# A change to a kernel

A Trainium2 kernel in raw Bass. Each change is traced through the code before it is run; then its result is given, and at the end why.

## The inputs

From the reference program:

~~~python
D_MODEL = 1024
BATCH = 1
SEQ = 512
DEPTH = 2
GRID_W = 64
CTX_LEN = 256
HEAD_DIM = 64
ROPE_BASE = 10000.0
NORM_EPS = 1e-6
BLOCK = 128
A_HEADS = 8
A_KV_HEADS = 2
A_GROUP = A_HEADS // A_KV_HEADS
A_WINDOW = 128
A_WIDTH = A_HEADS * HEAD_DIM
A_KV_WIDTH = A_KV_HEADS * HEAD_DIM
B_INNER = D_MODEL
B_HEAD_DIM = 64
B_HEADS = B_INNER // B_HEAD_DIM
B_GROUPS = 2
B_HPG = B_HEADS // B_GROUPS
B_STATE = 128
B_CONV = 5
B_CHUNK = 128
B_XBC = B_INNER + 2 * B_GROUPS * B_STATE
C_HEADS = D_MODEL // (2 * HEAD_DIM)
C_VDIM = 2 * HEAD_DIM
C_WIDTH = C_HEADS * C_VDIM
EVEN_SPLITS = (A_WIDTH, A_KV_WIDTH, A_KV_WIDTH, A_WIDTH, B_INNER, B_XBC, 2 * B_HEADS)
EVEN_IN = A_WIDTH + A_KV_WIDTH + A_KV_WIDTH + A_WIDTH + B_INNER + B_XBC + 2 * B_HEADS
EVEN_MIX = A_WIDTH + B_INNER
ODD_IN = 4 * C_WIDTH
N_EVEN = (DEPTH + 1) // 2
N_ODD = DEPTH // 2
kernel_name = 'hybrid_swa_ssd_diffattn_prefix_trunk'
~~~

The reference program's inputs, by name, type and shape:

~~~text
x: float32 [1, 512, 1024]
c: float32 [1, 1024]
ctx: float32 [1, 256, 1024]
c_ctx: float32 [1024]
mod_w: float32 [2, 1024, 3072]
mod_b: float32 [2, 3072]
norm_w: float32 [2, 1024]
ev_w_in: float32 [1, 1024, 3872]
ev_w_out: float32 [1, 1536, 1024]
ev_q_norm: float32 [1, 64]
ev_k_norm: float32 [1, 64]
ev_sink: float32 [1, 8]
ev_conv_w: float32 [1, 5, 1536]
ev_conv_b: float32 [1, 1536]
ev_dt_bias: float32 [1, 2, 16]
ev_a_log: float32 [1, 2, 16]
ev_d_skip: float32 [1, 16]
ev_ssm_norm: float32 [1, 1024]
od_w_in: float32 [1, 1024, 4096]
od_w_out: float32 [1, 1024, 1024]
od_q_norm: float32 [1, 64]
od_k_norm: float32 [1, 64]
od_lambda: float32 [1, 4, 64]
od_head_norm: float32 [1, 128]
~~~

## The kernel

This version passes the check below. Parts that the changes do not touch are left out, as marked.

~~~python
from contextlib import ExitStack
import math
import numpy as np
import concourse.bass as bass
from concourse import mybir
P = 128
D = 1024
KD = D // P
SEQ, CTX = 512, 256
NX, NC = SEQ // P, CTX // P
NT = NX + NC
TOK = SEQ + CTX
HD = 64
SLAB = 512
RING = 3
EPS = 1e-6
GRID_W = 64
ROPE_BASE = 10000.0
A_HEADS, A_KV = 8, 2
A_GROUP = A_HEADS // A_KV
A_W = A_HEADS * HD
A_KVW = A_KV * HD
B_HEADS, B_G, B_N = 16, 2, 128
B_INNER = D
TAPS = 5
XBC = B_INNER + 2 * B_G * B_N
FT = XBC // P
COL_Q, COL_K = 0, A_W
COL_V = COL_K + A_KVW
COL_GA = COL_V + A_KVW
COL_Z = COL_GA + A_W
COL_XBC = COL_Z + B_INNER
COL_DT = COL_XBC + XBC
KVDT = 2 * A_KVW + 2 * B_HEADS
EVEN_MIX = A_W + B_INNER
KM = EVEN_MIX // P
C_HEADS, C_V = 8, 128
LAMBDA_INIT = 0.8 - 0.6 * math.exp(-0.3)
SCALE = HD ** -0.5
NEG = -1e30
F32 = mybir.dt.float32
BF16 = mybir.dt.bfloat16
ALU = mybir.AluOpType
ACT = mybir.ActivationFunctionType
AXX = mybir.AxisListType.X
ROW_C, ROW_CC, ROW_NORM, ROW_MODB = 0, 8, 16, 32
ROWS1 = 64
ROW_TAP, ROW_CONVB, ROW_SSM, ROW_HEAD = 0, TAPS * FT, TAPS * FT + FT, TAPS * FT + FT + KD
ROWS2 = ROW_HEAD + 1
SEGS = (("x", 0, SEQ, NX), ("c", SEQ, CTX, NC))
STEPS = [(1, 5), (1, 4), (1, 3), (1, 2), (1, 1), (1, 0), (0, 4), (0, 5), (0, 0), (0, 1), (0, 2), (0, 3)]
STEP = {s: n for n, s in enumerate(STEPS)}
FIRST_STEP, LAST_STEP = ((1, NT - 1), (0, NX)), ((1, 0), (0, NX - 1))
QUADS = 2 * len(STEPS)
def quad(n):
    d, c = STEPS[n // 2]
    return d, c, 2 * (1 - d) + n % 2
Z_PARTS, O_PARTS = 4, 6
T_ORDER = (4, 5, 0, 1, 2, 3)
HALF_READ = ("opart", 0, T_ORDER[-1], O_PARTS // 2 - 1)
EXTRA_PLACES = {("mod", 0, 3): RING, ("kvdt",): RING + 1}
def stages_layer0():
    st = [("params", 0)]
# ... lines 64 to 106 left out
    fill = {1: ("mod", 1, 1), 2: ("ga", 1, 1), 3: ("mod", 1, 2), 4: ("ga", 2, 1), 5: ("mod", 1, 3), 6: ("ga", 1, 0),
            7: ("mod", 1, 4), 8: ("ga", 2, 0), 9: ("mod", 1, 5), 10: ("ga", 3, 0), 11: ("ga", 3, 1)}
# ... lines 109 to 140 left out
    fill = [("z", t, n) for n in range(2) for t in T_ORDER]
# ... lines 142 to 160 left out
    for n in range(2):
        for t in T_ORDER:
            parts = [[("opart", n, t, j)] for j in range(O_PARTS - 1)] + [[("out0", n, t)]]
            if late:
                for j, stage in late.pop(0):
                    parts[j].insert(0, stage)
            pieces += parts
    heads = [(t, g, i) for t in T_ORDER for g in range(A_KV) for i in range(A_GROUP)]
    for n in range(0, len(heads) + 2, 2):
        now, past = heads[n:n + 2], heads[n - 2:n] if n >= 2 else []
        st += [("score",) + h for h in now]
        if past:
            st.append(("ptr",) + past[0])
        st += [("expo",) + h for h in now] + [("pnorm",) + h for h in now]
        st += pieces.pop(0)
        if past:
            st.append(("ptr",) + past[1])
        st += pieces.pop(0)
        if past and past[1][2] == A_GROUP - 1:
            st.append(("pv",) + past[1][:2])
    for piece in pieces:
        st += piece
        if piece[0][0] == "out0" and piece[0][1] == 1:
            t = piece[0][2]
            st += {5: [("norm", 1, 4)], 0: [("norm", 1, 5)], 1: [("norm", 1, 0)], 2: [("norm", 1, 1)],
                   3: [("norm", 1, 2)]}.get(t, [])
            if t == 1:
                st += [("trn", 1, k, 1) for k in range(0, KD, 2)]
    return st
def stages_layer1():
    st = [("k1", 0, 4), ("norm", 1, NX - 1), ("k1", 0, 5)]
    st += [("trn", 1, k, 0) for k in range(KD)] + [("rope", "k1", 0, 4), ("rope", "k1", 0, 5)]
    for kind, tiles in (("k1", NX), ("q1", NX), ("v1", NT)):
        for t in range(tiles):
            st += [(kind, 0, t)] + ([("rope", kind, 0, t)] if kind != "v1" else [])
    fill = [("g1", 0, 0)] + [u for t in range(1, 4) for u in (("g1", 0, t), ("k1", 1, t - 1))]
    fill += [("k1", 1, t) for t in range(3, NT)]
    fill += [("q1", 1, t) for t in range(NX)] + [("v1", 1, t) for t in range(NT)]
    fill += [("g1", 1, t) for t in range(NX)] + [("out1a", n, t) for n in range(2) for t in range(NX)]
    fill += [("out1b", n, t) for n in range(2) for t in range(NX)]
    work = [(h, t) for h in range(C_HEADS) for t in range(NX)]
    out_turn = {11: 0, 13: 1, 15: 2, 19: 3, 23: 4, 27: 5, 31: 6}
    ropes = []
    st += [("hk", 0, 1), ("hq", 0), ("hk", 0, 0)]
    for n in range(len(work)):
        h, t = work[n]
        st += [("sc1", h, t, c) for c in range(2)]
        if h < C_HEADS - 1 and t < 3:
            st.append((("hk", h + 1, 1), ("hq", h + 1), ("hk", h + 1, 0))[t])
        if n in out_turn:
            st.append(("otr", out_turn[n]))
        if n >= 1:
            st.append(("ptr1",) + work[n - 1])
        st.append(("exp1", h, t))
        if n == 10:
            st.append(("gates", 1))
        st += ropes + [("comb1", h, t)]
        now = [fill.pop(0) for _ in range(1 + (n in (1, 2, 3, 9)))]
        st += now
        ropes = [("rope",) + u for u in now if u[0] in ("k1", "q1")]
        if n >= 1:
            st.append(("pv1",) + work[n - 1])
        if n == 16:
            st.append(("gatesum", 1))
        if n >= 5 and n % 4 == 1:
            st.append(("hnorm", n // 4 - 1))
    st += [("ptr1",) + work[-1], fill.pop(0), ("pv1",) + work[-1], ("hnorm", C_HEADS - 1)] + fill
    st.append(("otr", C_HEADS - 1))
    st += [("out1", n, t) for n in range(2) for t in range(NX)]
    return st
STAGES = stages_layer0() + stages_layer1()
def count_stages():
    seen, out = {}, {}
    for s in STAGES:
        seen[s[0]] = seen.get(s[0], 0) + 1
        out[s] = seen[s[0]]
    return out, seen
AT, TOTAL = count_stages()
assert len(AT) == len(STAGES)
def at(*stage):
    return AT[stage]
UNIT_STAGES = ("params", "mod", "modsum", "modcol", "xbc", "kvdt", "dt", "diag", "q", "ga", "z", "ytr", "out0",
               "k1", "v1", "q1", "g1", "hq", "hk", "pv1", "otr", "out1a", "out1b", "out1")
UNITS = [s for s in STAGES if s[0] in UNIT_STAGES and s != ("modcol", 0)]
UNIT = {s: n for n, s in enumerate(UNITS)}
BANKS = (0, 1, 7)
THREE_BANKS = range(UNIT[("kvdt", 0)], max(UNIT[s] for s in UNITS if s[0] == "xbc") + 1)
def unit_banks():
    bank, turn = [None] * len(UNITS), [None] * len(UNITS)
    last, turns, held = [-2, -1, -3], [0, 0, 0], set()
    for n, s in enumerate(STAGES):
        u = {"zpart": ("z",), "opart": ("out0",)}.get(s[0], (s[0],)) + (s[1:3] if s[0] in ("zpart", "opart") else s[1:])
        if u not in UNIT:
            continue
        m = UNIT[u]
        if bank[m] is None:
            if m in THREE_BANKS and u[0] != "kvdt":
                bank[m] = {"xbc": 1 - u[-1]}.get(u[0], 2)
            else:
                bank[m] = min((b for b in range(3 if m in THREE_BANKS else 2) if b not in held), key=lambda b: last[b])
            turn[m] = turns[bank[m]]
            turns[bank[m]] += 1
            last[bank[m]] = n
            held.add(bank[m])
        if s == u:
            held.remove(bank[m])
    return bank, turn
UNIT_BANK, UNIT_TURN = unit_banks()
def slabs_of(stage):
    kind = stage[0]
    if kind == "mod":
        return [stage]
    if kind == "xbc":
        return [("xbc", stage[1] // 4)]
    if kind in ("kvdt", "q", "ga"):
        return [(kind,)]
    if kind == "z":
        return [("z", stage[2])]
    if kind == "out0":
        return [("out0", stage[1], 0), ("out0", stage[1], 1)]
    if kind in ("k1", "v1", "q1", "g1", "out1"):
        return [(kind, stage[1])]
    if kind in ("out1a", "out1b"):
        return [("out1", stage[1])]
    return []
SLABS, LAST_USE = [], {}
for _s in UNITS:
    for _k in slabs_of(_s):
        if _k not in LAST_USE:
            SLABS.append(_k)
        LAST_USE[_k] = UNIT[_s]
SLAB_NO = {k: n for n, k in enumerate(SLABS)}
SLAB_DMAS = [2 if k == ("kvdt",) else 1 for k in SLABS]
FREED, PLACE, LANDED = {}, [], []
_free_at, _landed = [-1] * RING, [0] * RING
for _n, _k in enumerate(SLABS):
    if _k in EXTRA_PLACES:
        PLACE.append(EXTRA_PLACES[_k])
        LANDED.append(16 * SLAB_DMAS[_n])
        continue
    _p = _free_at.index(min(_free_at))
    if _free_at[_p] >= 0:
        FREED.setdefault(math.ceil(_free_at[_p]), []).append(_n)
    _free_at[_p] = LAST_USE[_k] - 0.5 * (_k == ("out0", 0, 0))
    _landed[_p] += 16 * SLAB_DMAS[_n]
    PLACE.append(_p)
    LANDED.append(_landed[_p])
HALF_SLAB = SLAB_NO[("out0", 1, 1)]
assert PLACE[HALF_SLAB] == PLACE[SLAB_NO[("out0", 0, 0)]]
def ordinal(kinds):
    return {s: n for n, s in enumerate([s for s in STAGES if s[0] in kinds])}
TR = ordinal(("xtr", "qtr"))
TRN = ordinal(("trn",))
TRNS = len(TRN)
STATEU = {}
for _s in STAGES:
    if (_s[0] == "inter" and _s[1:] not in FIRST_STEP) or (_s[0] == "state" and _s[1:] not in LAST_STEP):
        for _g in range(B_G):
            STATEU[_s + (_g,)] = len(STATEU)
MOD_ON_CHIP = [(0, s) for s in range(4)]
MOD_STORE = {s: n for n, s in enumerate([s for s in STAGES if s[0] == "modsum" and s[1:] not in MOD_ON_CHIP])}
SCORE = ordinal(("score",))
SC1 = ordinal(("sc1",))
HEADU = ordinal(("q", "k1", "q1"))
HEADN = {s: n - NT for s, n in HEADU.items()}
GATE = ordinal(("ga", "z", "g1"))
GATES = list(GATE)
PVS = [s for s in STAGES if s[0] == "pv"]
PV1S = [s for s in STAGES if s[0] == "pv1"]
def rope_tables():
    n_freq = HD // 4
    tok = np.arange(SEQ)
    inv = (np.float32(ROPE_BASE) ** (-np.arange(n_freq, dtype=np.float32) / n_freq)).astype(np.float32)
    row = (tok // GRID_W).astype(np.float32)[:, None] * inv
    col = (tok % GRID_W).astype(np.float32)[:, None] * inv
    ang = np.concatenate([row, row, col, col], -1).astype(np.float32)
    cos, sin = np.cos(ang), np.sin(ang)
    sign = np.where((np.arange(HD) // n_freq) % 2 == 0, -1.0, 1.0).astype(np.float32)
    both = np.stack([cos, sin * sign])
    return np.ascontiguousarray(both.reshape(2, NX, P, HD).transpose(2, 0, 1, 3).reshape(P, 2 * NX * HD)
                                ).astype(np.float32)
def triangles():
    k, j = np.arange(P)[:, None], np.arange(P)[None, :]
    parts = [k == j, k <= j, k >= j, k > j, k < j]
    parts = [np.asarray(m, np.float32) for m in parts]
    parts += [np.where(j >= k, 0.0, NEG), np.where(j <= k, 0.0, NEG)]
    parts += [k % 32 == np.arange(2)[None, :]]
    return np.ascontiguousarray(np.concatenate(parts, 1)).astype(np.float32)
def build(nc, ins, out):
# ... lines 350 to 353 left out
    mod_dram = nc.dram_tensor("mod_rows_dram", (2, 2, 3 * D), F32, kind="Internal").ap()
    la_dram = nc.dram_tensor("la_rows_dram", (2, NT * B_HEADS, P), F32, kind="Internal").ap()
    with ExitStack() as ctx:
        def sb(name, width, dt=F32):
            return ctx.enter_context(nc.sbuf_tensor(name, [P, width], dt))[:, :]
        def sem(name):
            return ctx.enter_context(nc.semaphore(name))
        ps = ctx.enter_context(nc.psum_tensor("ps", [P, 8, 512], F32))[:, :, :]
# ... lines 362 to 365 left out
        POOL = 19456
        pool_mem = sb("pool_mem", POOL)
        def carve(start, width):
            assert start + width <= POOL, (start, width)
            return pool_mem[:, start:start + width]
# ... lines 371 to 435 left out
        oT = [carve(first + j * SEQ, SEQ) for first, count in ((6144, 4), (D, 2), (8192, 2)) for j in range(count)]
# ... lines 437 to 471 left out
        unit_ready = sem("unit_ready")
        unit_done = [sem(f"unit_done{n}") for n in BANKS]
# ... lines 474 to 491 left out
            "cb_ready", "ex_ready", "em_ready", "intra_ready", "ysum_done"))
        back_ready, sel_ready, exp_ready = sem("back_ready"), sem("sel_ready"), sem("exp_ready")
        coef_ready, xw_ready, yinit_done, yadd_done = (sem(n) for n in (
            "coef_ready", "xw_ready", "yinit_done", "yadd_done"))
        st_ready, st_done, h_ready = sem("st_ready"), sem("st_done"), sem("h_ready")
        trn_ready, trn_done = sem("trn_ready"), [sem(f"trn_done{n}") for n in range(2)]
        gate_tanh, head_sq, head_ss, head_rstd, qk_ready = (sem(n) for n in (
            "gate_tanh", "head_sq", "head_ss", "head_rstd", "qk_ready"))
        score_ready, nmax_ready, prob_ready, probn_ready, pt_ready, pt_done = (sem(n) for n in (
            "score_ready", "nmax_ready", "prob_ready", "probn_ready", "pt_ready", "pt_done"))
        pv_ready, pv_done = sem("pv_ready"), sem("pv_done")
        gated_y, y_sq, y_rstd, y_ready, x1_ready = (sem(n) for n in (
            "gated_y", "y_sq", "y_rstd", "y_ready", "x1_ready"))
        gates_ready, pads_ready = sem("gates_ready"), sem("pads_ready")
        o_sq, o_rstd, o_ready, o_gated = sem("o_sq"), sem("o_rstd"), sem("o_ready"), sem("o_gated")
        sc_ready, nmax1, prob1_ready, a_ready, pt1_ready, pt1_done = (sem(n) for n in (
            "sc_ready", "nmax1", "prob1_ready", "a_ready", "pt1_ready", "pt1_done"))
        lam_ready, lam_exp = sem("lam_ready"), sem("lam_exp")
        out_ready, early_ready, middle_ready = sem("out_ready"), sem("early_ready"), sem("middle_ready")
        dve_chain, act_chain, pool_chain = sem("dve_chain"), sem("act_chain"), sem("pool_chain")
        pool_start = sem("pool_start")
        def chained(eng, chain):
            n = [0]
            def link(instr):
                n[0] += 1
                instr.then_inc(chain, 1)
                eng.wait_ge(chain, n[0])
            return link
        def wait_unit(eng, stage):
            eng.wait_ge(unit_ready, UNIT[stage] + 1)
        def wait_done(eng, stage):
            n = UNIT[stage]
            eng.wait_ge(unit_done[UNIT_BANK[n]], UNIT_TURN[n] + 1)
        def bank_of(stage):
            return ps[:, BANKS[UNIT_BANK[UNIT[stage]]], :]
        def done_sem(stage):
            return unit_done[UNIT_BANK[UNIT[stage]]]
        def pair(n):
            b = 2 + 2 * (n % 2)
            return ps[:, b:b + 2, :].rearrange("p b n -> p (b n)")
        pt_bank = ps[:, 6:8, :].rearrange("p b n -> p (b n)")
        pv_bank = ps[:, 7, 256:512]
        def part_of(stage):
            return mod_part0[:, stage[2] % 2, :] if stage[1:] in MOD_ON_CHIP else mod_part
        def slab_ap(key):
            n = SLAB_NO[key]
            if key in EXTRA_PLACES:
                return mod_slab if key[0] == "mod" else kv_slab
            k = 6 if key[0] == "out0" else KD
            return ring[:, PLACE[n] * KD * SLAB:PLACE[n] * KD * SLAB + k * SLAB].rearrange(
                "p (k n) -> p k n", k=k)
        def slab_source(key):
            kind = key[0]
            view = lambda w: w.rearrange("(k p) n -> p k n", p=P)
            if kind == "mod":
                return view(ins["mod_w"][key[1]])[:, :, key[2] * SLAB:(key[2] + 1) * SLAB]
# ... lines 548 to 561 left out
        def local_tiles(t):
            return [] if t >= NX else list(range(max(0, t - 1), min(NX - 1, t + 1) + 1))
        block = ctx.enter_context(nc.Block())
        @block.sync
        def _(sp):
# ... lines 567 to 578 left out
            def load_slab(n):
                key, dst, arrived = SLABS[n], slab_ap(SLABS[n]), slab_in[PLACE[n]]
                if key == ("kvdt",):
                    view = w_even.rearrange("(k p) n -> p k n", p=P)
                    sp.dma_start(dst[:, :, 0:2 * A_KVW], view[:, :, COL_K:COL_K + 2 * A_KVW]).then_inc(arrived, 16)
                    sp.dma_start(dst[:, :, 2 * A_KVW:KVDT], view[:, :, COL_DT:COL_DT + 2 * B_HEADS]
                                 ).then_inc(arrived, 16)
                else:
                    sp.dma_start(dst, slab_source(key)).then_inc(arrived, 16)
            def load_tile(t):
                src = x_in[t * P:(t + 1) * P, :] if t < NX else ctx_in[(t - NX) * P:(t - NX + 1) * P, :]
                sp.dma_start(xin[:, t, :], src).then_inc(x_in_s[t], 16)
# ... lines 591 to 606 left out
            for stage in STAGES:
# ... lines 608 to 620 left out
                for n in FREED.get(UNIT.get(stage), []):
                    if n == HALF_SLAB:
                        continue
                    sp.wait_ge(unit_ready, UNIT[stage] + 1)
                    load_slab(n)
            for n in range(2):
                for t in range(NX):
                    sp.wait_ge(out_ready, at("out1", n, t))
                    sp.dma_start(out_v[t * P:(t + 1) * P, n * SLAB:(n + 1) * SLAB],
                                 x1[:, t, n * SLAB:(n + 1) * SLAB]).then_inc(out_stored, 16)
            sp.wait_ge(out_stored, 16 * 2 * NX)
        @block.tensor
        def _(pe):
            def begin(stage):
                n = UNIT[stage]
                if UNIT_TURN[n] >= 1:
                    pe.wait_ge(unit_done[UNIT_BANK[n]], UNIT_TURN[n])
                return ps[:, BANKS[UNIT_BANK[n]], :]
            def slab_landing(key):
                n = SLAB_NO[key]
                pe.wait_ge(slab_in[PLACE[n]], LANDED[n])
                return slab_ap(key)
            def slabs(stage):
                return [slab_landing(key) for key in slabs_of(stage)]
            def project(stage, width, lhs_of, rhs_of, count):
                bank = begin(stage)
                for k in range(count):
                    mm = pe.matmul(bank[:, 0:width], lhs_of(k), rhs_of(k), start=(k == 0), stop=(k == count - 1))
                mm.then_inc(unit_ready, 1)
            def token_major(stage, t, width=SLAB):
                (w,) = slabs(stage)
                project(stage, width, lambda k: hT[:, k, t * P:(t + 1) * P], lambda k: w[:, k, 0:width], KD)
            def feature_major(stage, f, s):
                (w,) = slabs(stage)
                _, first, count, _ = SEGS[s]
                project(stage, count, lambda k: w[:, k, f * P:(f + 1) * P],
                        lambda k: hT[:, k, first:first + count], KD)
            def turn(stage, blocks):
                bank = begin(stage)
                for j, b in enumerate(blocks):
                    mm = pe.transpose(bank[:, j * P:(j + 1) * P], b, ident)
                mm.then_inc(unit_ready, 1)
            def wait_hT(layer):
                for b in range(2):
                    pe.wait_ge(xt_done[b] if layer == 0 else trn_done[b], NT if layer == 0 else TRNS // 2)
            for stage in STAGES:
                kind, a = stage[0], stage[1:]
                if kind == "params":
# ... lines 669 to 674 left out
                    bank = begin(stage)
                    pe.transpose(bank[:, 0:count], rows, ident[0:count, 0:count]).then_inc(unit_ready, 1)
                elif kind == "mod":
                    pe.wait_ge(silu_c_ready, 1)
                    (w,) = slabs(stage)
                    bank = begin(stage)
                    for k in range(KD):
                        strip = 32 * (k % 4)
                        mm = pe.matmul(bank[strip:strip + 32, :], silu_wide[:, 2 * k:2 * k + 32], w[:, k, :],
                                       start=(k < 4), stop=(k >= 4))
                    mm.then_inc(unit_ready, 1)
                elif kind == "modsum":
                    wait_done(pe, ("mod",) + a)
                    bank = begin(stage)
                    pe.matmul(bank[0:2, :], pick, part_of(stage), start=True, stop=True).then_inc(unit_ready, 1)
                elif kind == "modcol":
                    if a[0] == 1:
                        pe.wait_ge(mod_rows, 16)
                        bank = begin(stage)
                        pe.transpose(bank[:, 0:32], mod_blk, ident[0:32, 0:32]).then_inc(unit_ready, 1)
                elif kind == "modpick":
                    wait_done(pe, ("mod", 0) + a)
# ... lines 697 to 750 left out
                elif kind == "dt":
                    pe.wait_ge(dta_ready, 1)
                    pe.wait_ge(tri_in, 16)
                    bank = begin(stage)
                    dta = dta_v.rearrange("p (d n) -> p d n", d=2)
                    if a[0] == 0:
# ... lines 757 to 761 left out
                    else:
                        for j in range(2):
                            mm = pe.matmul(bank[0:NT * B_HEADS, j * P:(j + 1) * P], dta[:, j, :], (le, ge)[j],
                                           start=(j == 0), stop=True, skip_group_check=True)
                    mm.then_inc(unit_ready, 1)
                elif kind == "diag":
                    c = a[0]
                    if c == 0:
                        pe.wait_ge(silu_ready, at("silu", 11))
                    bank = begin(stage)
                    for g in range(B_G):
                        mm = pe.matmul(bank[:, g * P:(g + 1) * P], bct[:, g, c * P:(c + 1) * P],
                                       bct[:, 2 + g, c * P:(c + 1) * P], start=(g == 0), stop=True,
                                       skip_group_check=True)
                    mm.then_inc(unit_ready, 1)
                elif kind == "cb":
                    d, c = a
                    if STEP[a] >= 1:
                        pe.wait_ge(em_ready, 2 * STEP[a])
                    else:
                        pe.wait_ge(unit_done[2], UNIT_BANK.count(2))
                    pe.matmul(ps[:, 7, 0:P], bct[:, 1 - d, c * P:(c + 1) * P], bct[:, 3 - d, c * P:(c + 1) * P],
                              start=True, stop=True).then_inc(cb_ready, 1)
                elif kind in ("inter", "state"):
                    d, c = a
                    if stage + (0,) not in STATEU:
                        continue
                    if kind == "inter":
                        pe.wait_ge(h_ready, STEP[(d, c)] - (d == 0))
                    else:
                        pe.wait_ge(xw_ready, STEP[(d, c)] + 1 - (d == 0))
                    for g in range(B_G):
                        n = STATEU[stage + (g,)]
                        if n == 0:
                            pe.wait_ge(tr_done, sum(1 for s in TR if s[0] == "xtr"))
                        if n >= 2:
                            pe.wait_ge(st_done, n - 1)
                        lhs = bct[:, 2 + g, c * P:(c + 1) * P] if kind == "inter" else btok[:, c, g, :]
                        rhs = (hst if kind == "inter" else xw)[:, g * 512:(g + 1) * 512]
# ... lines 801 to 819 left out
                elif kind in ("z", "zpart"):
# ... lines 821 to 829 left out
                    if kind == "z":
                        mm.then_inc(unit_ready, 1)
                elif kind == "score":
                    t, g, i = a
# ... lines 834 to 885 left out
                elif kind in ("out0", "opart"):
# ... lines 887 to 901 left out
                    if kind == "out0":
                        mm.then_inc(unit_ready, 1)
                    elif stage == HALF_READ:
                        mm.then_inc(half_read, 1)
# ... lines 906 to 912 left out
                elif kind == "hq":
                    h = a[0]
                    pe.wait_ge(qk_ready, NT + HEADN[("q1", h // 4, NX - 1)] + 1)
                    turn(stage, [q1v[:, h // 4, t, h % 4 * P:(h % 4 + 1) * P] for t in range(NX)])
                elif kind == "hk":
                    h, s = a
                    pe.wait_ge(qk_ready, NT + HEADN[("k1", h // 4, NT - 1)] + 1)
                    turn(stage, [k1v[:, h // 4, t, h % 4 * P:(h % 4 + 1) * P]
                                 for t in (range(NX) if s == 0 else range(NX, NT))])
                elif kind == "sc1":
# ... lines 923 to 930 left out
                    if t == 0:
                        wait_done(pe, ("hq", h))
                        wait_done(pe, ("hk", h, 0))
                        wait_done(pe, ("hk", h, 1))
                    for lo, hi in ((0, 512), (512, TOK)):
                        for comp in range(2):
# ... lines 937 to 939 left out
                            if hi == TOK:
                                mm.then_inc(sc_ready, 1)
                elif kind == "ptr1":
                    n = at(*stage) - 1
                    if n == 0:
# ... lines 945 to 947 left out
                    pe.wait_ge(a_ready, n + 1)
                    for j in range(NT):
                        mm = pe.transpose(pt_bank[:, j * P:(j + 1) * P], prob1[:, 0, j * P:(j + 1) * P], ident)
                    mm.then_inc(pt1_ready, 1)
                elif kind == "pv1":
                    h, t = a
                    pe.wait_ge(pt1_done, at(*stage))
                    if t == 0 and h % 4 == 0:
                        for tile in range(NT):
                            wait_done(pe, ("v1", h // 4, tile))
                    bank = begin(stage)
                    for j in range(NT):
                        mm = pe.matmul(bank[:, 0:P], probT1[:, j, :], v1v[:, j, h * P:(h + 1) * P],
                                       start=(j == 0), stop=(j == NT - 1))
                    mm.then_inc(unit_ready, 1)
                elif kind == "otr":
                    pe.wait_ge(o_ready, a[0] + 1)
                    turn(stage, [g1v[:, t, a[0] * P:(a[0] + 1) * P] for t in range(NX)])
                elif kind in ("out1a", "out1b", "out1"):
                    first, count = {"out1a": (0, 4), "out1b": (4, 2), "out1": (6, 2)}[kind]
                    if a == (0, 0):
                        for h in range(first, first + count):
                            wait_done(pe, ("otr", h))
                    (w,) = slabs(stage)
                    project(stage, SLAB, lambda k: oT[first + k][:, a[1] * P:(a[1] + 1) * P],
                            lambda k: w[:, first + k, :], count)
        @block.vector
        def _(dve):
            link = chained(dve, dve_chain)
            V = nc.vector
            def ropes(src, groups, wtab, wrow, token_tile, ta, tb):
                v = src.rearrange("p (h d) -> p h d", d=HD)
                a = ta[:, 0:groups * HD].rearrange("p (h d) -> p h d", d=HD)
                if token_tile >= NX:
                    link(V.tensor_tensor(a, v, wrow.unsqueeze(1).to_broadcast([P, groups, HD]), ALU.mult))
                    return
                cos = wtab[:, 0, token_tile, :].unsqueeze(1).to_broadcast([P, groups, HD])
                V.tensor_tensor(a, v, cos, ALU.mult)
                pairs = src.rearrange("p (m b j) -> p m b j", b=2, j=HD // 4)
                turned = tb[:, 0:groups * HD].rearrange("p (m b j) -> p m b j", b=2, j=HD // 4)
                sin = wtab[:, 1, token_tile, :].rearrange("p (a b j) -> p a b j", b=2, j=HD // 4)
                for b in range(2):
                    for half in range(2):
                        o = turned.rearrange("p (h a) b j -> p h a b j", a=2)[:, :, half, b, :]
# ... lines 992 to 996 left out
            def gain_tables(tab, raw, wq, wk):
                for w, row in ((0, wq), (1, wk)):
                    V.tensor_tensor(tab[:, w, 0, :, :], raw[:, 0, :, :],
                                    row.unsqueeze(1).to_broadcast([P, NX, HD]), ALU.mult)
                    m = row.rearrange("p (a b j) -> p a b j", a=2, b=2)
                    for half in range(2):
                        for b in range(2):
                            at_ = slice((2 * half + b) * 16, (2 * half + b + 1) * 16)
                            last = V.tensor_tensor(tab[:, w, 1, :, at_], raw[:, 1, :, at_],
                                                   m[:, half, 1 - b, :].unsqueeze(1).to_broadcast([P, NX, 16]),
                                                   ALU.mult)
                link(last)
# ... lines 1009 to 1011 left out
            for stage in STAGES:
                kind, a = stage[0], stage[1:]
                if kind == "params":
                    wait_unit(dve, stage)
                    dst, count = ((vec1, ROWS1), (vec2, ROWS2))[a[0]]
                    V.tensor_copy(dst, bank_of(stage)[:, 0:count]).then_inc(done_sem(stage), 1)
                    wait_done(dve, stage)
                    if a[0] == 0:
# ... lines 1020 to 1113 left out
                elif kind == "dtv":
                    if True:
# ... lines 1116 to 1121 left out
                        for t in range(NT):
                            wait_done(dve, ("kvdt", t))
                        raw4 = dt_raw.rearrange("p (t d h) -> p d t h", t=NT, d=2)
                        v, e, u, w, m, n_ = (dt_tmp[:, j, :] for j in range(6))
# ... lines 1126 to 1235 left out
                elif kind == "gae":
                    f, s = a
                    _, first, count, _ = SEGS[s]
                    unit = ("ga", f, s)
                    dve.wait_ge(gate_tanh, GATE[unit] + 1)
                    V.scalar_tensor_tensor(out=gaT[:, f, first:first + count], in0=gate_th[:, 0:count],
                                           scalar=1.0, in1=bank_of(unit)[:, 0:count], op0=ALU.add, op1=ALU.mult
                                           ).then_inc(done_sem(unit), 1)
                elif kind in ("q", "rope"):
                    if kind == "rope":
# ... lines 1246 to 1256 left out
                    if stage == ("k1", 0, 4):
                        dve.wait_ge(rope1_in, 16)
                        dve.wait_ge(x1_ready, 2 * NT)
                        gain_tables(rope_t1, rope_raw1, qkw[:, 128:192], qkw[:, 192:256])
                        V.tensor_copy(stat[:, 186:187], ones[:, 0:1]).then_inc(pads_ready, 1)
# ... lines 1262 to 1319 left out
                elif kind == "z":
                    t, n_ = a
                    n = GATE[stage]
                    dve.wait_ge(gate_tanh, n + 1)
                    V.scalar_tensor_tensor(out=zg, in0=gate_thz[:, n % 2, :], scalar=1.0, in1=bank_of(stage),
                                           op0=ALU.add, op1=ALU.mult).then_inc(done_sem(stage), 1)
                    wait_done(dve, stage)
                    part = yacc[:, t, n_ * SLAB:(n_ + 1) * SLAB]
                    V.tensor_tensor(part, part, zg, ALU.mult).then_inc(gated_y, 1)
                elif kind == "ynorm":
# ... lines 1330 to 1332 left out
                                    ).then_inc(y_ready, 1)
                elif kind == "ytr":
                    t, half = a
                    wait_unit(dve, stage)
                    gain = vec2[:, ROW_SSM + 4 * half:ROW_SSM + 4 * half + 4]
                    V.tensor_tensor(hT[:, 4 * half:4 * half + 4, t * P:(t + 1) * P],
                                    bank_of(stage).rearrange("p (k t) -> p k t", k=4),
                                    gain.unsqueeze(2).to_broadcast([P, 4, P]), ALU.mult).then_inc(done_sem(stage), 1)
                elif kind == "gatesum":
                    layer = a[0]
                    if layer == 0:
                        dve.wait_ge(gate_in, 16 * 3)
                        V.tensor_tensor(gate_bc, gate_bc, gate_b.unsqueeze(1).to_broadcast([P, 2, D]), ALU.add
                                        ).then_inc(gates_ready, 1)
                        dve.wait_ge(gates_ready, 1)
                    else:
                        dve.wait_ge(gate1_in, 16 * 2)
                        link(V.tensor_tensor(gate_bc1, gate_bc1, gate_b1, ALU.add))
                elif kind in ("out0", "out1a", "out1b", "out1"):
                    n, t = a
                    u = at(*stage) - 1
                    told = {"out0": x1_ready, "out1a": early_ready, "out1b": middle_ready, "out1": out_ready}[kind]
                    if stage == ("out0", 0, T_ORDER[0]):
                        dve.wait_ge(xres_in, 16 * NT)
                    wait_unit(dve, stage)
                    if kind == "out0":
                        tmp, gate = res_tmp[:, u % 2, :], gate_bc[:, 0 if t < NX else 1, n * SLAB:(n + 1) * SLAB]
                    else:
                        tmp, gate = res_tmp1[:, u % 2, :], gate_bc1[:, n * SLAB:(n + 1) * SLAB]
                    if stage == ("out1b", 0, 0):
                        dve.wait_ge(early_ready, 2 * NX)
                    if stage == ("out1", 0, 0):
                        dve.wait_ge(middle_ready, 2 * NX)
                    if u >= 2:
                        dve.wait_ge(told, u - 1)
                    V.tensor_tensor(tmp, bank_of(stage), gate, ALU.mult).then_inc(done_sem(stage), 1)
                    wait_done(dve, stage)
                    part = x1[:, t, n * SLAB:(n + 1) * SLAB]
                    V.tensor_tensor(part, part, tmp, ALU.add).then_inc(told, 1)
                elif kind == "g1":
                    n_, t = a
                    n = GATE[stage]
                    dve.wait_ge(gate_tanh, n + 1)
                    V.scalar_tensor_tensor(out=g1v[:, t, n_ * SLAB:(n_ + 1) * SLAB], in0=gate_th1, scalar=1.0,
                                           in1=bank_of(stage), op0=ALU.add, op1=ALU.mult
                                           ).then_inc(done_sem(stage), 1)
                elif kind == "comb1":
                    h, t = a
                    n = at(*stage) - 1
                    if n == 0:
                        dve.wait_ge(lam_exp, 1)
# ... lines 1384 to 1391 left out
                    V.scalar_tensor_tensor(out=p0, in0=p1, scalar=rinv[:, r + 1:r + 2], in1=p0,
                                           op0=ALU.mult, op1=ALU.add).then_inc(a_ready, 1)
                elif kind == "pv1":
                    h, t = a
                    dve.wait_ge(o_sq, at(*stage))
                    if h % 4 == 0:
                        wait_done(dve, ("g1", h // 4, t))
                    part = g1v[:, t, h * P:(h + 1) * P]
                    r = 2 * (at(*stage) - 1) % 8
                    V.scalar_tensor_tensor(out=part, in0=bank_of(stage)[:, 0:P], scalar=rinv[:, r:r + 1], in1=part,
                                           op0=ALU.mult, op1=ALU.mult).then_inc(done_sem(stage), 1)
                elif kind == "hnorm":
                    h = a[0]
                    dve.wait_ge(o_rstd, h + 1)
                    for tile in range(NX):
                        wait_done(dve, ("pv1", h, tile))
                    g3 = g1v[:, :, h * P:(h + 1) * P]
                    V.tensor_tensor(g3, g3, rs_o[:, h * NX:(h + 1) * NX].unsqueeze(2).to_broadcast([P, NX, P]),
# ... lines 1410 to 1417 left out
        def _(act):
            link = chained(act, act_chain)
            A = nc.scalar
            act.dma_start(slab_ap(SLABS[0]), slab_source(SLABS[0])).then_inc(slab_in[0], 16)
            for stage in STAGES:
# ... lines 1423 to 1427 left out
                elif kind == "mod":
# ... lines 1429 to 1432 left out
                    if (layer, s) in MOD_ON_CHIP and s >= 2:
                        act.wait_ge(pick_ready, s - 1)
                    A.copy(part_of(stage), bank_of(stage)).then_inc(done_sem(stage), 1)
                elif kind == "modsum":
                    layer, s = a
                    wait_unit(act, stage)
                    A.copy(mod_part[0:2, :], bank_of(stage)[0:2, :]).then_inc(done_sem(stage), 1)
                    wait_done(act, stage)
                    act.dma_start(mod_dram[layer, :, s * SLAB:(s + 1) * SLAB], mod_part[0:2, :]
# ... lines 1442 to 1446 left out
                elif kind == "norm":
# ... lines 1448 to 1450 left out
                    else:
                        act.wait_ge(x1_ready, at("out0", 1, t))
                    if at(*stage) > 1:
                        act.wait_ge(sq_ready, at(*stage) - 1)
# ... lines 1455 to 1510 left out
                elif kind == "dt":
                    if a[0] == 0:
                        act.wait_ge(dta_ready, 1)
                        A.activation(bias_v, bias_v, ACT.Ln).then_inc(dt_exp, 1)
                        wait_unit(act, stage)
                        A.activation(decay, bank_of(stage)[:, 0:384], ACT.Exp).then_inc(dt_exp, 1)
                    elif a[0] == 2:
                        wait_unit(act, stage)
                        A.copy(la_rows, bank_of(stage)[0:NT * B_HEADS, 0:2 * P]).then_inc(done_sem(stage), 1)
                        wait_done(act, stage)
                        act.dma_start(la_dram.rearrange("d r t -> r d t"),
                                      la_rows.rearrange("r (d t) -> r d t", d=2)).then_inc(la_stored, 16)
                    else:
                        wait_unit(act, stage)
                        A.activation(cdec, bank_of(stage)[:, 0:192], ACT.Exp).then_inc(done_sem(stage), 1)
                elif kind == "ex":
                    n = a[0]
# ... lines 1528 to 1540 left out
                elif kind in ("ga", "z", "g1"):
# ... lines 1542 to 1546 left out
                    if n >= back:
                        wait_done(act, GATES[n - back])
                    A.activation(dst, bank_of(stage)[:, 0:count], ACT.Tanh, scale=0.5).then_inc(gate_tanh, 1)
                elif kind in ("q", "k1", "q1"):
                    n = HEADU[stage]
                    t = a[-1]
                    wait_unit(act, stage)
                    if kind == "q":
# ... lines 1555 to 1559 left out
                        link(A.copy(buf[:, A_W:640], kraw[:, t, :]))
                        A.copy(buf[:, 0:A_W], bank_of(stage)).then_inc(done_sem(stage), 1)
                    else:
                        buf, sq = (k1v if kind == "k1" else q1v)[:, a[0], t, :], sq1[n % 2]
                        if stage == ("k1", 0, 0):
                            act.wait_ge(pads_ready, 2)
                        A.copy(buf, bank_of(stage)).then_inc(done_sem(stage), 1)
                    wait_done(act, stage)
                    back = 2 if n > NT else 1
# ... lines 1569 to 1620 left out
                elif kind == "gates":
# ... lines 1622 to 1632 left out
                    else:
                        wait_unit(act, ("hk", 3, 0))
                        act.dma_start(gate_bc1, mod_dram[1, 0, 2 * D:3 * D].partition_broadcast(P)
                                      ).then_inc(gate1_in, 16)
# ... lines 1637 to 1651 left out
                elif kind == "v1":
# ... lines 1653 to 1655 left out
                    wait_unit(act, stage)
                    A.copy(v1v[:, a[1], a[0] * SLAB:(a[0] + 1) * SLAB], bank_of(stage)).then_inc(done_sem(stage), 1)
                elif kind == "exp1":
                    h, t = a
# ... lines 1660 to 1692 left out
        def _(pool):
            link = chained(pool, pool_chain)
            G = nc.gpsimd
            pool.wait_ge(pool_start, 1)
            def inverse_root(dst, src, count):
                link(G.tensor_scalar(dst, src, 1.0 / count, EPS, ALU.mult, ALU.add))
                return G.tensor_tensor(dst, dst, neg_half[:, 0:dst.shape[1]], ALU.pow)
            for stage in STAGES:
# ... lines 1701 to 1722 left out
                elif kind == "hnorm":
                    h = a[0]
                    pool.wait_ge(o_sq, at("pv1", h, NX - 1))
                    inverse_root(rs_o[:, h * NX:(h + 1) * NX], ss_o[:, h * NX:(h + 1) * NX], C_V).then_inc(o_rstd, 1)
                elif kind == "ex":
# ... lines 1728 to 1765 left out
_INS = ["x", "c", "ctx", "c_ctx", "mod_w", "mod_b", "norm_w", "ev_w_in", "ev_w_out", "ev_q_norm", "ev_k_norm",
        "ev_sink", "ev_conv_w", "ev_conv_b", "ev_dt_bias", "ev_a_log", "ev_d_skip", "ev_ssm_norm", "od_w_in",
        "od_w_out", "od_q_norm", "od_k_norm", "od_lambda", "od_head_norm"]
def kernel(**inputs):
# ... lines 1770 to 1778 left out
    for name, a in data.items():
        arrays[f"in_{name}_dram"] = a
        aps[name] = nc.dram_tensor(f"in_{name}_dram", a.shape, _mybir.dt.from_np(a.dtype), kind="ExternalInput").ap()
    out = nc.dram_tensor("out_0_dram", (1, SEQ, D), _mybir.dt.float32, kind="ExternalOutput").ap()
# ... lines 1783 to 1786 left out
~~~

## The check

Each version is built for the chip and then run in the instruction-level simulator with its race detector on. The run must end, and the outputs must be finite and agree with the reference within bounds. A version can fail by a data race, a semaphore race, a deadlock, NaN or inf, wrong values, a read of memory that it has not written, or a refusal by the build. The simulator fills memory that was never written with NaN and refuses most reads of bytes that still belong to an earlier tile.

## Change 1, to the kernel above

~~~diff
--- before.py
+++ after.py
@@ -197,7 +197,6 @@
     fill += [("k1", 1, t) for t in range(3, NT)]
     fill += [("q1", 1, t) for t in range(NX)] + [("v1", 1, t) for t in range(NT)]
     fill += [("g1", 1, t) for t in range(NX)] + [("out1a", n, t) for n in range(2) for t in range(NX)]
-    fill += [("out1b", n, t) for n in range(2) for t in range(NX)]
     work = [(h, t) for h in range(C_HEADS) for t in range(NX)]
     out_turn = {11: 0, 13: 1, 15: 2, 19: 3, 23: 4, 27: 5, 31: 6}
     ropes = []
@@ -215,7 +214,7 @@
         if n == 10:
             st.append(("gates", 1))
         st += ropes + [("comb1", h, t)]
-        now = [fill.pop(0) for _ in range(1 + (n in (1, 2, 3, 9)))]
+        now = [fill.pop(0) for _ in range(0 if n in (19, 23, 27, 30) else 1 + (n in (1, 2, 3, 9)))]
         st += now
         ropes = [("rope",) + u for u in now if u[0] in ("k1", "q1")]
         if n >= 1:
@@ -224,8 +223,8 @@
             st.append(("gatesum", 1))
         if n >= 5 and n % 4 == 1:
             st.append(("hnorm", n // 4 - 1))
-    st += [("ptr1",) + work[-1], fill.pop(0), ("pv1",) + work[-1], ("hnorm", C_HEADS - 1)] + fill
-    st.append(("otr", C_HEADS - 1))
+    st += [("ptr1",) + work[-1]] + fill + [("pv1",) + work[-1], ("hnorm", C_HEADS - 1)]
+    st += [("out1p", 0, 0), ("out1p", 0, 1), ("otr", C_HEADS - 1)]
     st += [("out1", n, t) for n in range(2) for t in range(NX)]
     return st
 STAGES = stages_layer0() + stages_layer1()
@@ -240,7 +239,7 @@
 def at(*stage):
     return AT[stage]
 UNIT_STAGES = ("params", "mod", "modsum", "modcol", "xbc", "kvdt", "dt", "diag", "q", "ga", "z", "ytr", "out0",
-               "k1", "v1", "q1", "g1", "hq", "hk", "pv1", "otr", "out1a", "out1b", "out1")
+               "k1", "v1", "q1", "g1", "hq", "hk", "pv1", "otr", "out1a", "out1")
 UNITS = [s for s in STAGES if s[0] in UNIT_STAGES and s != ("modcol", 0)]
 UNIT = {s: n for n, s in enumerate(UNITS)}
 BANKS = (0, 1, 7)
@@ -249,12 +248,15 @@
     bank, turn = [None] * len(UNITS), [None] * len(UNITS)
     last, turns, held = [-2, -1, -3], [0, 0, 0], set()
     for n, s in enumerate(STAGES):
-        u = {"zpart": ("z",), "opart": ("out0",)}.get(s[0], (s[0],)) + (s[1:3] if s[0] in ("zpart", "opart") else s[1:])
+        u = {"zpart": ("z",), "opart": ("out0",), "out1p": ("out1",)}.get(s[0], (s[0],))
+        u += s[1:3] if s[0] in ("zpart", "opart") else s[1:]
         if u not in UNIT:
             continue
         m = UNIT[u]
         if bank[m] is None:
-            if m in THREE_BANKS and u[0] != "kvdt":
+            if u == ("otr", C_HEADS - 1):
+                bank[m] = 2
+            elif m in THREE_BANKS and u[0] != "kvdt":
                 bank[m] = {"xbc": 1 - u[-1]}.get(u[0], 2)
             else:
                 bank[m] = min((b for b in range(3 if m in THREE_BANKS else 2) if b not in held), key=lambda b: last[b])
@@ -280,7 +282,7 @@
         return [("out0", stage[1], 0), ("out0", stage[1], 1)]
     if kind in ("k1", "v1", "q1", "g1", "out1"):
         return [(kind, stage[1])]
-    if kind in ("out1a", "out1b"):
+    if kind == "out1a":
         return [("out1", stage[1])]
     return []
 SLABS, LAST_USE = [], {}
@@ -507,7 +509,7 @@
         sc_ready, nmax1, prob1_ready, a_ready, pt1_ready, pt1_done = (sem(n) for n in (
             "sc_ready", "nmax1", "prob1_ready", "a_ready", "pt1_ready", "pt1_done"))
         lam_ready, lam_exp = sem("lam_ready"), sem("lam_exp")
-        out_ready, early_ready, middle_ready = sem("out_ready"), sem("early_ready"), sem("middle_ready")
+        out_ready, early_ready = sem("out_ready"), sem("early_ready")
         dve_chain, act_chain, pool_chain = sem("dve_chain"), sem("act_chain"), sem("pool_chain")
         pool_start = sem("pool_start")
         def chained(eng, chain):
@@ -779,7 +781,7 @@
                     if STEP[a] >= 1:
                         pe.wait_ge(em_ready, 2 * STEP[a])
                     else:
-                        pe.wait_ge(unit_done[2], UNIT_BANK.count(2))
+                        pe.wait_ge(unit_done[2], UNIT_BANK[:THREE_BANKS.stop].count(2))
                     pe.matmul(ps[:, 7, 0:P], bct[:, 1 - d, c * P:(c + 1) * P], bct[:, 3 - d, c * P:(c + 1) * P],
                               start=True, stop=True).then_inc(cb_ready, 1)
                 elif kind in ("inter", "state"):
@@ -963,14 +965,29 @@
                 elif kind == "otr":
                     pe.wait_ge(o_ready, a[0] + 1)
                     turn(stage, [g1v[:, t, a[0] * P:(a[0] + 1) * P] for t in range(NX)])
-                elif kind in ("out1a", "out1b", "out1"):
-                    first, count = {"out1a": (0, 4), "out1b": (4, 2), "out1": (6, 2)}[kind]
+                elif kind == "out1a":
                     if a == (0, 0):
-                        for h in range(first, first + count):
+                        for h in range(4):
                             wait_done(pe, ("otr", h))
                     (w,) = slabs(stage)
-                    project(stage, SLAB, lambda k: oT[first + k][:, a[1] * P:(a[1] + 1) * P],
-                            lambda k: w[:, first + k, :], count)
+                    project(stage, SLAB, lambda k: oT[k][:, a[1] * P:(a[1] + 1) * P], lambda k: w[:, k, :], 4)
+                elif kind in ("out1p", "out1"):
+                    unit = ("out1",) + a
+                    parted = ("out1p",) + a in AT
+                    if kind == "out1p" and a == (0, 0):
+                        for h in range(4, C_HEADS - 1):
+                            wait_done(pe, ("otr", h))
+                    if kind == "out1" and a == (0, 0):
+                        wait_done(pe, ("otr", C_HEADS - 1))
+                    (w,) = slabs(unit)
+                    first = C_HEADS - 1 if kind == "out1" and parted else 4
+                    end = C_HEADS - 1 if kind == "out1p" else C_HEADS
+                    bank = begin(unit) if first == 4 else bank_of(unit)
+                    for k in range(first, end):
+                        mm = pe.matmul(bank, oT[k][:, a[1] * P:(a[1] + 1) * P], w[:, k, :], start=(k == 4),
+                                       stop=(k == C_HEADS - 1))
+                    if kind == "out1":
+                        mm.then_inc(unit_ready, 1)
         @block.vector
         def _(dve):
             link = chained(dve, dve_chain)
@@ -1348,10 +1365,10 @@
                     else:
                         dve.wait_ge(gate1_in, 16 * 2)
                         link(V.tensor_tensor(gate_bc1, gate_bc1, gate_b1, ALU.add))
-                elif kind in ("out0", "out1a", "out1b", "out1"):
+                elif kind in ("out0", "out1a", "out1"):
                     n, t = a
                     u = at(*stage) - 1
-                    told = {"out0": x1_ready, "out1a": early_ready, "out1b": middle_ready, "out1": out_ready}[kind]
+                    told = {"out0": x1_ready, "out1a": early_ready, "out1": out_ready}[kind]
                     if stage == ("out0", 0, T_ORDER[0]):
                         dve.wait_ge(xres_in, 16 * NT)
                     wait_unit(dve, stage)
@@ -1359,10 +1376,8 @@
                         tmp, gate = res_tmp[:, u % 2, :], gate_bc[:, 0 if t < NX else 1, n * SLAB:(n + 1) * SLAB]
                     else:
                         tmp, gate = res_tmp1[:, u % 2, :], gate_bc1[:, n * SLAB:(n + 1) * SLAB]
-                    if stage == ("out1b", 0, 0):
+                    if stage == ("out1", 0, 0):
                         dve.wait_ge(early_ready, 2 * NX)
-                    if stage == ("out1", 0, 0):
-                        dve.wait_ge(middle_ready, 2 * NX)
                     if u >= 2:
                         dve.wait_ge(told, u - 1)
                     V.tensor_tensor(tmp, bank_of(stage), gate, ALU.mult).then_inc(done_sem(stage), 1)
~~~

### Trace

1. Hunks in order.
   - `fill` loses its 8 `out1b` stages.
   - `now` pops nothing at n = 19, 23, 27, 30.
   - The tail becomes `ptr1`, the remaining `fill`, `pv1`, `hnorm`, then `out1p` (0,0), `out1p` (0,1) and `otr` 7.
   - `UNIT_STAGES` loses `out1b`.
   - `unit_banks` maps `out1p` to its `out1` unit and forces `otr` 7 into index 2, which is PSUM bank 7.
   - `slabs_of` loses `out1b`.
   - `middle_ready` goes.
   - The first `cb` wait counts bank-2 units only over `UNIT_BANK[:THREE_BANKS.stop]`.
   - On TensorE, `out1a` takes heads 0..3, `out1p` takes 4..6, and `out1` takes 7 (parted) or 4..7.
   - On VectorE, `out1b` goes and the first `out1` waits on `early_ready`.

2. Does `fill` run out, or leave something behind? The new length is 1 + 6 + 3 + 4 + 6 + 4 + 8 = 32. The loop pops 24 singles, 4 doubles (n = 1, 2, 3, 9) and 4 zeros, which is 32. No pop meets an empty list, and the tail's `fill` is empty. At n = 31 the last pop is index 31, `out1a` (1,3).

3. Do the skipped turns put a producer after its consumer? For n from 10 to 18 the index is n + 4. `g1` (1,0..2), indices 20..22, sit at n = 16, 17, 18. `g1` (1,3), index 23, moves from n = 19 to n = 20. `pv1` of work[19] = (4,3) is also in n = 20, and `st += now` precedes it, so `wait_done(dve, ("g1", h // 4, t))` is reached after the `g1` stage on every engine. `v1` (1,·) stays at n = 10..15, before `pv1` (4,0) at n = 17. `out1a` (0,0), index 24, is at n = 21, and its last needed `otr` 3 is at n = 19. `gatesum` 1 at n = 16 still precedes it. The order holds.

4. Bank allocation at the tail. The final units are `otr` 6, `out1a` (1,3), `pv1` (7,2), `pv1` (7,3), `out1` (0,0) and (0,1) (given banks at their `out1p`), `otr` 7. With `last` as key, indices 0 and 1 alternate. Call them p, q, p, q for the first four. `out1p` (0,0) then takes p and (0,1) takes q. Both stay in `held`, because `s == u` is false for `out1p`. `otr` 7 would find `min` over nothing among two banks, but it goes to 2 by the new branch. At `out1` (0,0) and (0,1) the bank is already set, and `held.remove` finds p, then q. `out1` (0,2) takes p and (0,3) takes q, with turns one higher. No empty `min`, no KeyError.

5. Do `unit_ready` counts still match `UNIT`? `out1p` is not in `UNITS` and does not increment, since `if kind == "out1"` guards `then_inc`. TensorE's increments come in the order `otr` 7, `out1` (0,0), `out1` (0,1), and that is the `UNITS` order. The Trainium skill's TensorE page says matmuls start and complete in program order, so the count `UNIT[stage] + 1` means that unit. `FREED.get(UNIT.get(stage), [])` for `out1p` looks up `None` and gives an empty list.

6. Could `out1p` deadlock? (0,0) calls `begin(unit)` and waits for bank p's previous turn, `pv1` (7,2). (0,1) waits for `pv1` (7,3). VectorE releases both at its `pv1` stages, which precede `hnorm` 7 and need no `out1` result. `otr` 7 then waits for `o_ready` ≥ 8, from `hnorm` 7. That needs only the `pv1` units and Pool's `o_rstd`. `out1` (0,0) waits for `otr` 7. No cycle appears.

7. Is bank 7 free when `otr` 7 writes all 512 columns? `pt_bank` spans banks 6 and 7. Six blocks of 128 cover bank 6 and columns 0..255 of bank 7, so each `ptr1` uses bank 7. The last `ptr1` is (7,3). The following `pv1` has `pe.wait_ge(pt1_done, at(*stage))`, value 32, before it reads `probT1`, so the copy out of `pt_bank` is complete. The body of that copy is left out, but `probT1` could not be read whole otherwise. TensorE reaches `otr` 7 after that wait, and no later stage names `pt_bank`. `begin` also waits for the earlier bank-2 turns, met long before. The layer-0 `pv_bank` columns belong to finished stages.

8. The `cb` wait. Outside `THREE_BANKS` the allocator has `range(2)`, so all bank-2 units except `otr` 7 lie below `THREE_BANKS.stop`. The slice therefore gives the former total. Left as a full count it would have waited on `otr` 7 for ever; the slice closes that.

9. Accumulation. For `out1` (0,0), `out1p` issues k = 4 with `start=True`, then 5 and 6, and `out1` issues k = 7 with `start=False, stop=True`. In between come `out1p` (0,1) in the other bank and the transposes in bank 7. By the skill's PSUM page a `first_mm` clears only its own 2 KiB bank, so the open partials keep their bits. `out1` (0,2) onward has `first = 4`, calls `begin`, and starts at k = 4. With `out1a` on 0..3, every head is summed once.

10. Who fills `oT` before the reads? `out1p` (0,0) waits on `otr` 4, 5, 6, and (0,1) follows on the same queue. k = 7 comes after `wait_done(pe, ("otr", 7))`, which maps to `unit_done[2]` ≥ turn + 1. The `otr` evacuation body is left out; former `otr` units already varied in bank, so an access through `bank_of` and `done_sem` is expected but not visible. `oT[4]` and `oT[5]` are now read to the end. The old tail also read them in its last `out1b` stages, while `res_tmp1` and `x1` were being written, and no later stage refills that pool region in the printed lines.

11. Weights. `("out1", n)` is first used by `out1a` and last by `out1`, as before. `slabs(unit)` with an `out1` key yields one slab, so `(w,)` unpacks, and its `LANDED` wait stands. The relative order of slab uses is unchanged, so the ring places keep their sense.

12. VectorE waits. `early_ready` reaches 8 over `out1a` and is awaited at `out1` (0,0). That covers both the `x1` read after `out1a`'s adds and the reuse of `res_tmp1[0]`, last read by `out1a` u = 6. For u ≥ 2, `out_ready` ≥ u − 1 covers alternate buffers. The removed `middle_ready` wait guarded only `out1b`. SyncE's stores wait on `out_ready`, which rises after the final add.

13. Do skipped fills strip an implicit ordering? At n = 30 the only unit is `pv1` (7,1), between `pv1` (7,0) and `otr` 6. `begin` still guards each bank. The waits that protect `probT1`, `prob1` and `rinv` are partly in left-out lines. The printed ones (`a_ready`, `pt1_done`, `o_sq`, `unit_done`) are tied to the tiles rather than to fills. A hidden dependence cannot be excluded, nor can a left-out use of `out1b`, but nothing printed points to either.

14. Forecast: the version should pass. The riskiest new access is `otr` 7 writing bank 7 over the last probability transpose. `pe.wait_ge(pt1_done, at(*stage))` in the preceding `pv1` closes it. The held partial sums are kept by separate banks and by `start=(k == 4)`.

Verdict before the run: it passes the check (chance of passing: 90 in 100).

### Result

The version passed the check. It also gave the right result on a Trainium2 chip.

## Why change 1 passed

A near version deadlocked:

~~~text
DeadlockException: Deadlock detected!
simulate(): machine quiescent with 16 timeline(s) still parked — deadlock:
  Core 0: PE waits for ACT, ACT waits for PE.
  Core 0: PE is stuck at I-791 (Matmult, kernel.py:785): unit_done7 (Sem108) is 18 and must be >= 19. ACT I-7830 (Activation, kernel.py:1701) would add 1, but comes 839 instructions after I-6510, where ACT is stuck.
  Core 0: ACT is stuck at I-6510 (Activation, kernel.py:1564): unit_ready (Sem105) is 51 and must be >= 52. PE I-801 (Matmult, kernel.py:650) would add 1, but comes 9 instructions after I-7
~~~

From that version to this one:

~~~diff
--- before.py
+++ after.py
@@ -782,5 +782,5 @@
                         pe.wait_ge(em_ready, 2 * STEP[a])
                     else:
-                        pe.wait_ge(unit_done[2], UNIT_BANK.count(2))
+                        pe.wait_ge(unit_done[2], UNIT_BANK[:THREE_BANKS.stop].count(2))
                     pe.matmul(ps[:, 7, 0:P], bct[:, 1 - d, c * P:(c + 1) * P], bct[:, 3 - d, c * P:(c + 1) * P],
                               start=True, stop=True).then_inc(cb_ready, 1)
~~~

The change puts one late unit, `("otr", C_HEADS - 1)`, on index 2 (PSUM bank 7) through `bank[m] = 2`. That raises `UNIT_BANK.count(2)` by one, while the first layer-0 `cb` matmul waits on `unit_done[2]` before it writes `ps[:, 7, 0:P]`. The slice `UNIT_BANK[:THREE_BANKS.stop].count(2)` keeps the threshold at the units evacuated before that point; every other unit outside `THREE_BANKS` draws from `range(2)`.

The near version differs in this line alone. Its message shows TensorE at a Matmult with `unit_done7` at 18 and needing 19. The missing increment is an Activation 839 instructions beyond where ScalarE is stuck: by the count, the evacuation of the last `otr`. ScalarE in turn waits for `unit_ready` 52, which a later TensorE matmul gives. The rule comes from the code and the message: a wait may not count an increment that its own queue makes possible only by instructions behind that wait.

The other risks also close. The partial sums of `out1p` sit in held banks, separate from each other and from bank 7, and the skill's PSUM page says `first_mm` clears bits only in its own bank. `pt1_done` in the last `pv1` precedes the last `otr`.

The trace in hindsight. The forecast was right, and step 8 decided it: it named the full count as a wait on `otr` 7 "for ever", which the near version's run shows.

Recounted: `fill` holds 32 and the loop pops 24 + 8 = 32; `g1` (1,3), index 23, falls at n = 20, and `out1a` (0,0) at n = 21.

Step 7 rested on the left-out copy from `pt_bank`, step 10 on the left-out `otr` evacuation, and step 13 on left-out waits for `probT1` and `rinv`. The pass under the race detector, and the right result on the chip, settle these doubts for this program.

To carry over. When a change gives a late unit to a bank whose semaphore an early wait counts in full at build time, check that the count stops at the units that finish before that wait.
